# A change to a kernel

A Trainium2 kernel in raw Bass. Each change is traced through the code before it is run; then its result is given, and at the end why.

## The inputs

From the reference program:

~~~python
D_MODEL = 1024
BATCH = 1
SEQ = 256
DEPTH = 2
GRID_W = 64
CTX_LEN = 256
N_MOD = 9
D_FF = 2816
EPS = 1e-6
ROPE_BASE = 10000.0
RET_WIDTH = D_MODEL // 2
RET_HEADS = 4
RET_HEAD_DIM = RET_WIDTH // RET_HEADS
RET_CHUNK = 128
S5_WIDTH = D_MODEL - RET_WIDTH
S5_GROUP = 16
S5_GROUPS = S5_WIDTH // S5_GROUP
S5_STATE = 64
S5_DT_MIN = 0.001
S5_DT_MAX = 0.1
AB_IN_WIDTH = 4 * RET_WIDTH + S5_WIDTH
NA_HEADS = 16
NA_HEAD_DIM = D_MODEL // NA_HEADS
NA_KH_MAX = 8
NA_KW = 16
NA_QBLOCK_W = 16
NA_KSPAN_W = 2 * NA_KW
NEG_INF = -1e30
kernel_name = "hybrid_retention_s5_natten_macaron_dit"
~~~

The reference program's inputs, by name, type and shape:

~~~text
x: float32 [1, 256, 1024]
c: float32 [1, 1024]
ctx: float32 [1, 256, 1024]
c_ctx: float32 [1024]
w_mod: float32 [2, 1024, 9216]
b_mod: float32 [2, 9216]
norm_g: float32 [2, 3, 1024]
ffn_w1: float32 [2, 2, 1024, 5632]
ffn_w2: float32 [2, 2, 2816, 1024]
w_in_ab: float32 [1, 1024, 2560]
w_out_ab: float32 [1, 1024, 1024]
ret_decay_logit: float32 [1, 2, 4]
s5_lam_re: float32 [1, 2, 32, 64]
s5_lam_im: float32 [1, 2, 32, 64]
s5_log_dt: float32 [1, 2, 32]
s5_b_re: float32 [1, 2, 32, 64, 16]
s5_b_im: float32 [1, 2, 32, 64, 16]
s5_c_re: float32 [1, 2, 32, 16, 64]
s5_c_im: float32 [1, 2, 32, 16, 64]
s5_d: float32 [1, 512]
s5_glu_w: float32 [1, 512, 512]
s5_glu_b: float32 [1, 512]
na_w_qkv: float32 [1, 1024, 3072]
na_w_o: float32 [1, 1024, 1024]
na_rpb: float32 [1, 16, 15, 31]
final_g: float32 [1024]
~~~

## The kernel

This version passes the check below. Parts that the changes do not touch are left out, as marked.

~~~python
from contextlib import ExitStack
import numpy as np
import concourse.bass as bass
from concourse import mybir
F32 = mybir.dt.float32
F32R = mybir.dt.float32r
ALU = mybir.AluOpType
ACT = mybir.ActivationFunctionType
AX = mybir.AxisListType
P = 128
D = 1024
KT = D // P
# ... lines 13 to 27 left out
SEGMENTS = (
    [(f"ffn0.{s}", n) for s, n in (("up0", 12), ("down0", 8), ("up1", 10), ("down1", 8))]
    + [("s5_in", 2), ("ret_in", 8), ("glu", 2), ("ab_out", 4)]
# ... lines 31 to 35 left out
BASE, SIZE, ORDER = {}, {}, []
_n = 0
for _name, _count in SEGMENTS:
    BASE[_name], SIZE[_name] = _n, _count
# ... lines 40 to 62 left out
C_IDENT, C_SWAP, C_COS, C_SIN, C_STEP, C_WINDOW = 0, 128, 256, 512, 768, 896
C_END = 960
def shape_constants():
    c = np.zeros((P, C_END), np.float32)
    c[:, C_IDENT:C_IDENT + P] = np.eye(P)
# ... lines 68 to 91 left out
def weight_tiles(x):
# ... lines 93 to 104 left out
    put("ret_in", w_in[:8])
    put("glu", column_tiles(x["s5_glu_w"][0], 256))
# ... lines 107 to 112 left out
def laid_out(x):
# ... lines 114 to 129 left out
    skip = np.zeros((32, 16, 32), np.float32)
    skip[np.arange(32), :, np.arange(32)] = x["s5_d"][0].reshape(16, 32).T
    out["s5_skip"] = skip.reshape(32, 512)
    b = np.stack([x["s5_b_re"][0], x["s5_b_im"][0]]).reshape(2, 2, 16, 2, 64, 16)
    out["s5_b"] = b.transpose(3, 4, 0, 2, 1, 5).reshape(P, 1024)
    c = np.stack([x["s5_c_re"][0], x["s5_c_im"][0]]).reshape(2, 2, 16, 2, 16, 64)
    out["s5_c"] = c.transpose(3, 5, 0, 2, 1, 4).reshape(P, 1024)
    out["decay"] = np.repeat(x["ret_decay_logit"][0].reshape(1, 8), P, 0)
    p, hd, r, c = np.ogrid[0:P, 0:NH, 0:6, 0:GRID_W]
    at = hd * RELH * RELW + (5 - p // GRID_W + r) * RELW - 48 + p % GRID_W + c
    rpb = x["na_rpb"].reshape(-1)
    out["na_bias"] = rpb[np.clip(at, 0, rpb.size - 1)].reshape(P, NH * 6 * GRID_W)
    return {n: np.ascontiguousarray(a) for n, a in out.items()}
def program(nc, i, out):
    with ExitStack() as ctx:
        def sem(name):
            return ctx.enter_context(nc.semaphore(name))
        def sbuf(name, shape, dt=F32, scope=ctx):
            return scope.enter_context(nc.sbuf_tensor(name, shape, dt))
        const = sbuf("const", [P, C_END])
        ones = sbuf("ones", [P, P])
# ... lines 151 to 156 stand in the diff
        h = sbuf("h", [P, KT, T])
        a_hi = sbuf("a_hi", [P, KT, T], F32R)
        a_lo = sbuf("a_lo", [P, KT, T], F32R)
        w_raw = sbuf("w_raw", [P, 2, 2048])
        w_hi = sbuf("w_hi", [P, 2, 2048], F32R)
        w_lo = sbuf("w_lo", [P, 2, 2048], F32R)
        columns = sbuf("columns", [P, COLUMNS])
        bias_mod, gains, glu_b = columns[:, C_BIAS:C_GAIN], columns[:, C_GAIN:C_GLU], columns[:, C_GLU:C_COND]
        cond = sbuf("cond", [P, 2, D])
        half_pi = sbuf("half_pi", [P, 1])
        magic = sbuf("magic", [P, 1])
        cond_k = sbuf("cond_k", [P, KT, 2])
        modv = sbuf("modv", [P, 2 * CHUNKS, 2])
        mod_acc = sbuf("mod_acc", [P, 2, 2, 2])
        gain = sbuf("gain", [P, 2, KT])
        sq = sbuf("sq", [P, 2, T])
        sq_acc = sbuf("sq_acc", [P, T])
# ... lines 174 to 181 left out
        ps_sum = bank[3]
# ... lines 183 to 197 left out
        with ExitStack() as even:
# ... lines 199 to 202 left out
            with ExitStack() as s5:
                tcos = sbuf("tcos", [P, 2, 4, P], F32, s5)
                tsin = sbuf("tsin", [P, 2, 4, P], F32, s5)
                wb = sbuf("wb", [P, 4, 2, 4, 32], F32, s5)
                kt = sbuf("kt", [P, 2, 2, P], F32, s5)
# ... lines 208 to 214 left out
                cp = sbuf("cp", [P, 2, 2, 2, 10, 32], F32, s5)
                skip = sbuf("skip", [32, 16, 32], F32, s5)
# ... lines 217 to 246 left out
        hi_ready, lo_ready = sem("hi_ready"), sem("lo_ready")
        pe_done = sem("pe_done")
        ps_free = [sem("ps_free0"), sem("ps_free1")]
        mod_in = [sem("mod_in0"), sem("mod_in1")]
        h_in = [sem(f"h_in{n}") for n in range(KT // 2)]
        start_in = [sem(f"start_in{n}") for n in range(KT)]
        start_even, start_hi, start_lo = sem("start_even"), sem("start_hi"), sem("start_lo")
        start_product, start_copied, start_turned = sem("start_product"), sem("start_copied"), sem("start_turned")
        start_gain = sem("start_gain")
        mod_summed, mod_ready = sem("mod_summed"), sem("mod_ready")
        sil_ready, g_split = sem("sil_ready"), sem("g_split")
        sq_ready, sq_summed = sem("sq_ready"), sem("sq_summed")
        total_ready, std_ready = sem("total_ready"), sem("std_ready")
        rstd_ready, rstd_spread = sem("rstd_ready"), sem("rstd_spread")
        scaled_ready, a_hi_ready = sem("scaled_ready"), sem("a_hi_ready")
        a_ready, gain_ready = sem("a_ready"), sem("gain_ready")
        g_hi_ready, normed_lat = sem("g_hi_ready"), sem("normed_lat")
        dve_chain = sem("dve_chain")
        final_ready = sem("final_ready")
# ... lines 266 to 272 stand in the diff
        na_sem = {n: sem("na_" + n) for n in (
            "bias", "masked", "s", "added", "max", "exp", "recip", "scaled", "turned", "copied", "o",
            "hi", "mix")}
        out_stored = sem("out_stored")
        NORM_OF = (0, 2, 3, 5)
        FFN_T0 = (0, 0, 0, NCTX)
        NORM_T0 = (0, 0, 0, 0, 0, NCTX, NCTX)
        AFTER_NORM = ("ffn0.up0", "s5_in", "ffn1.up0", "ffn2.up0", "na_k", "ffn3.up0")
        def width(segment):
            if "down" in segment:
                return BLOCKS[int(segment[-1])] * P
            return 4 * 256 if segment == "glu" else 2048
        def g_base(segment):
            return 22 * int(segment[3]) + (BLOCKS[0] if segment.endswith("1") else 0)
        def segment_of(n):
            for s in ORDER:
                if BASE[s] <= n < BASE[s] + SIZE[s]:
                    return s
# ... lines 291 to 302 left out
        back = normed[:].rearrange("p n (d r j) -> p n d r j", d=2, r=2)
# ... lines 304 to 329 left out
        def c_products(engine, b, to, x):
            qd = slice(4 * b, 4 * b + 4)
            for n, (p, z) in enumerate(x):
                c = c_in[:, p, qd, :].rearrange("p c (a k) -> p c a k", a=1).broadcast_to([P, 4, 4, 16])
                l = pows[:, z, qd, :].rearrange("p c (n a) -> p c n a", a=1).broadcast_to([P, 4, 4, 16])
                ins = engine.tensor_tensor(to[n].rearrange("p (c n k) -> p c n k", c=4, n=4), c, l, ALU.mult)
            return ins
        def c_combine(engine, b, ri, of, op):
            for g in range(2):
                at = slice(64 * g, 64 * g + 64)
                ins = engine.tensor_tensor(cp[at, b % 2, :, ri, 1:9, 16 * g:16 * g + 16],
# ... lines 341 to 343 left out
        def table(x, pair):
            b, ql = pair // 2, pair % 2
            return x[:, b % 2, 2 * ql:2 * ql + 2, :].rearrange("p d (a j) -> p d a j", a=1).broadcast_to([P, 2, 2, P])
        def mixer_loads(sp, segment):
# ... lines 348 to 350 left out
            if segment == "ret_in":
# ... lines 352 to 354 left out
                sp.dma_start(skip[:].rearrange("p q c -> p (q c)"), i["s5_skip"]).then_inc(s5_sem["skip"], 16)
# ... lines 356 to 364 left out
        def _(sp):
# ... lines 366 to 373 left out
            def fetch_weights(n, size, slot):
                if not early(n, 2):
                    sp.wait_ge(lo_ready, n - 1)
                src = i["tiles"][bass.ds(n, 1), :, 0:size].rearrange("a p c -> (a p) c")
                sp.dma_start(w_raw[:, slot, 0:size], src).then_inc(w_in[slot], 16)
            def body(segment, it, last):
                for slot in range(2):
# ... lines 381 to 383 left out
                    elif not (last and slot):
                        fetch_weights(n + 1, width(segment), 1 - slot)
                    elif segment_of(BASE[segment] + SIZE[segment]):
                        fetch_weights(n + 1, width(segment_of(BASE[segment] + SIZE[segment])), 0)
# ... lines 388 to 395 left out
            sp.dma_start(const[:, C_IDENT:C_IDENT + P], i["const"][:, C_IDENT:C_IDENT + P]).then_inc(ident_in, 16)
# ... lines 397 to 403 left out
            sp.dma_start(const[:, P:C_END], i["const"][:, P:C_END]).then_inc(const_in, 16)
# ... lines 405 to 425 left out
        def _(act):
            def split_hi(n, size, slot):
# ... lines 428 to 430 left out
                nc.scalar.activation(w_hi[:, slot, 0:size], w_raw[:, slot, 0:size], ACT.Copy).then_inc(hi_ready, 1)
            def up(segment):
                t0 = FFN_T0[int(segment[3])]
                opens = segment in AFTER_NORM
                def finish(it, slot):
# ... lines 436 to 439 left out
                    nc.scalar.activation(g, gated[:, slot, t0:T], ACT.Copy).then_inc(g_hi_ready, 1)
                def body(it, last):
                    for slot in range(2):
                        nxt = width(segment) if not (last and slot) else width(segment_of(BASE[segment] + SIZE[segment]))
                        split_hi(BASE[segment] + 2 * it + slot + 1, nxt, 1 - slot)
                        finish(it, slot)
                if opens:
                    split_hi(BASE[segment] + 2, width(segment), 0)
# ... lines 448 to 466 left out
            def down(segment):
# ... lines 468 to 470 left out
                def step(t, slot, first=False):
                    if segment == "ab_out" and t == 0:
                        pass
                    elif not (isinstance(t, int) and t == tiles - 1):
                        split_hi(BASE[segment] + t + 1, width(segment), 1 - slot)
                    elif nxt:
                        split_hi(BASE[segment] + t + 1, width(nxt), 0)
# ... lines 478 to 520 left out
            def begin():
                def start_rows(m):
# ... lines 523 to 525 left out
                    nc.scalar.activation(start_row[:, m % 2, :], bank[m % 2][:, 0:2 * P], ACT.Copy).then_inc(start_copied, 1)
# ... lines 527 to 540 left out
                nc.scalar.activation(w_hi[:, 0, 0:512], w_raw[:, 0, 0:512], ACT.Copy).then_inc(start_hi, 1)
                nc.scalar.activation(w_hi[:, 0, 512:2048], w_raw[:, 0, 512:2048], ACT.Copy).then_inc(hi_ready, 1)
# ... lines 543 to 571 left out
            def mixer0():
                S, R = s5_sem, ret_sem
                base = BASE["ret_in"]
                norm(1)
                for j in range(2):
# ... lines 577 to 579 left out
                    for q in range(0, 2):
                        for s in range(4):
                            ins = nc.scalar.activation(
                                us[32 * s:32 * s + 32, 8 * j + q:8 * j + q + 5:4, :],
                                ps[j][32 * q:32 * q + 32, :, s::4], ACT.Copy)
                    ins.then_inc(S["us_act"], 1)
                def evacuate(j):
                    n = base + j
                    act.wait_ge(pe_done, n + 1)
                    p = ps[j % 2]
                    if j < 4:
                        nc.scalar.activation(qk[:, 2 * j:2 * j + 2, :], p[:, :, :], ACT.Copy).then_inc(R["qk"], 1)
                    elif j < 6:
                        nc.scalar.activation(vtok[:, :, (j - 4) * 256:(j - 3) * 256],
                                             p.rearrange("p a (b c) -> p (a b) c", b=2), ACT.Copy).then_inc(ps_free[j % 2], 1)
                    else:
                        nc.scalar.activation(gs[:, 2 * j - 12:2 * j - 10, :], p[:, :, :], ACT.Silu).then_inc(ps_free[j % 2], 1)
                def angles(b):
                    if b >= 2:
                        act.wait_ge(S["x"], 2 * b - 2)
                    for c in range(4):
                        ins = nc.scalar.activation(tsin[:, b % 2, c, :], const[:, C_STEP:C_STEP + P],
                                                   ACT.Copy, scale=turns[:, 4 * b + c:4 * b + c + 1])
# ... lines 603 to 605 left out
                def present_outputs(b):
# ... lines 607 to 609 left out
                    for ri in range(2):
                        for g in range(2):
                            at = slice(64 * g, 64 * g + 64)
                            ins = nc.scalar.activation(cp[at, b % 2, :, ri, 0::9, 16 * g:16 * g + 16],
                                                       c_in[at, ri, 4 * b:4 * b + 4, :].rearrange("p (q d) k -> p q d k", d=2),
                                                       ACT.Copy, scale=1.0 if ri == 0 else -1.0)
                    ins.then_inc(S["present"], 1)
                def scan_rates(pair):
                    if pair >= 2:
                        act.wait_ge(S["scan"], pair - 1)
                    for d in range(2):
                        ins = nc.scalar.activation(rates[:, pair % 2, d, :, 1:P],
                                                   ones[:, 1:P].rearrange("p (a j) -> p a j", a=1).broadcast_to([P, 2, P - 1]), ACT.Copy,
                                                   scale=r4[:, 2 * pair + d:2 * pair + d + 1])
                    ins.then_inc(S["rates"], 1)
                def sines(b):
                    act.wait_ge(S["frac"], b + 1)
                    nc.scalar.activation(tcos[:, b % 2], tsin[:, b % 2], ACT.Abs).then_inc(S["abs"], 1)
                    act.wait_ge(S["abs"], b + 1)
                    nc.scalar.activation(tsin[:, b % 2], tsin[:, b % 2], ACT.Sin, scale=-TWO_PI)
                    nc.scalar.activation(tcos[:, b % 2], tcos[:, b % 2], ACT.Sin, bias=half_pi[:, 0:1],
                                         scale=-TWO_PI).then_inc(S["tables"], 1)
                def turned(pair):
                    act.wait_ge(S["turned"], pair + 1)
                    nc.scalar.activation(vt[:, pair % 2].rearrange("p a b -> p (a b)"), bank[1 + pair % 2][:],
                                         ACT.Copy).then_inc(S["vt"], 1)
                def kernel_rows(pair):
                    b, ql = pair // 2, pair % 2
                    act.wait_ge(S["kmm"], 2 * b + 2)
# ... lines 639 to 646 stand in the diff
                    act.wait_ge(S["y"], pair + 1)
                    for t in range(4):
                        ins = nc.scalar.activation(y[32 * q:32 * q + 32, m, t::4],
                                                   bank[0][32 * t:32 * t + 32, q * P:(q + 1) * P], ACT.Gelu_apprx_tanh)
                    ins.then_inc(S["gelu"], 1)
                angles(0)
                present_outputs(0)
                scan_rates(0)
                scan_rates(1)
                split_hi(base + 1, 2048, 1)
                sines(0)
                evacuate(0)
                turned(0)
                turned(1)
                def slopes(hd):
                    act.wait_ge(R["loads"], 16)
                    act.wait_ge(R["gam"], 2)
                    act.wait_ge(S["v" if hd == 0 else "y"], 16)
                    nc.scalar.activation(decay_of[hd][:, 0, :], lag[:], ACT.Copy, scale=lg[4][:, 4 + hd:5 + hd]).then_inc(R["slope"], 1)
# ... lines 666 to 671 left out
                def keep(hd):
                    act.wait_ge(R["o"], hd + 1)
                    nc.scalar.activation(hsq[hd], ps_sum[:], ACT.Square).then_inc(R["osq"], 1)
                    nc.scalar.activation(heads[:, hd, :], ps_sum[:], ACT.Copy).then_inc(R["kept"], 1)
                def sigmoids(j):
                    act.wait_ge(pe_done, BASE["glu"] + j + 1)
# ... lines 678 to 681 left out
                for b in range(8):
                    if b:
                        gelu(2 * b - 1)
                    kernel_rows(2 * b)
                    kernel_rows(2 * b + 1)
                    split_hi(base + b + 2, 2048 if b < 6 else width("glu"), b % 2)
# ... lines 688 to 697 left out
                    gelu(2 * b)
# ... lines 699 to 708 left out
                gelu(15)
# ... lines 710 to 723 left out
                for hd in range(4):
                    act.wait_ge(R["mixed"], hd + 1)
                    nc.scalar.activation(a_hi[:, 4 + hd, :], heads[:, hd, :], ACT.Copy).then_inc(R["cast"], 1)
                down("ab_out")
            def mixer1():
                N = na_sem
                norm(4)
                for segment in ("na_k", "na_q", "na_v"):
                    for j in range(4):
# ... lines 733 to 737 left out
                        for m in range(2):
                            if segment == "na_q":
                                ins = nc.scalar.activation(
                                    q_t[:, 2 * j + m, :].rearrange("p (r c) -> p r c", c=GRID_W),
                                    p[:, m, NCTX:T].rearrange("p (r c) -> p r c", c=GRID_W)[:, :, ::-1],
                                    ACT.Copy, scale=0.125)
                            elif segment == "na_k":
                                ins = nc.scalar.activation(k_t[:, 2 * j + m, :], p[:, m, :], ACT.Copy)
                        if segment == "na_v":
                            ins = nc.scalar.activation(v_tok[:, :, j * 256:(j + 1) * 256],
                                                       p[:].rearrange("p a (b c) -> p (a b) c", b=2), ACT.Copy)
# ... lines 749 to 758 left out
                def copy_turned(j):
# ... lines 760 to 763 left out
                    nc.scalar.activation(prob_t[:, at:at + 2, :], ps[1][:, :, :], ACT.Copy).then_inc(N["copied"], 1)
                def high(tile):
                    act.wait_ge(N["o"], 4 * tile + 4)
                    nc.scalar.activation(
                        a_hi[:, tile, NCTX:T].rearrange("p (r c) -> p r c", c=GRID_W),
                        bank[tile % 2][:, 0:NLAT].rearrange("p (r c) -> p r c", c=GRID_W)[:, :, ::-1],
                        ACT.Copy).then_inc(N["hi"], 1)
# ... lines 771 to 792 left out
        def _(dve):
# ... lines 794 to 798 left out
            def split_lo(n, size, slot):
                dve.wait_ge(hi_ready, n + 1)
                nc.vector.tensor_tensor(w_lo[:, slot, 0:size], w_raw[:, slot, 0:size],
                                        w_hi[:, slot, 0:size].bitcast(F32), ALU.subtract).then_inc(lo_ready, 1)
# ... lines 803 to 825 left out
            def up(segment):
# ... lines 827 to 832 left out
                def low(j, slot):
                    dve.wait_ge(g_hi_ready, g_base(segment) + j + 1)
                    hi, lo = [x[:, bass.ds(j, 1), t0:T].rearrange("p a t -> p (a t)") for x in (g_hi, g_lo)]
                    nc.vector.tensor_tensor(lo, gated[:, slot, t0:T], hi.bitcast(F32), ALU.subtract).then_inc(g_split, 1)
                def body(it, last):
                    for slot in range(2):
                        nxt = width(segment) if not (last and slot) else width(segment_of(BASE[segment] + SIZE[segment]))
                        def between():
                            if not early(2 * it + slot, 1):
                                low(2 * it + slot - 1, 1 - slot)
                            split_lo(BASE[segment] + 2 * it + slot + 1, nxt, 1 - slot)
                        mod_beside(segment, it, slot, between)
                        gating(it, slot)
                if opens:
                    split_lo(BASE[segment] + 2, width(segment), 0)
                    gating(0, 0)
                    low(0, 0)
# ... lines 850 to 857 left out
                low(SIZE[segment] - 1, 1)
# ... lines 859 to 867 left out
            def down(segment):
# ... lines 869 to 876 left out
                def body(it, last):
                    for slot in range(2):
                        n = BASE[segment] + 2 * it + slot
                        def between():
                            if not (last and slot):
                                split_lo(n + 1, width(segment), 1 - slot)
                            elif nxt:
                                split_lo(n + 1, width(nxt), 1 - slot)
# ... lines 885 to 895 left out
            def norm(k_norm):
# ... lines 897 to 905 left out
                def scale(k):
                    nc.vector.tensor_tensor(scaled[:, k % 2, t0:T], h[:, k, t0:T], ps_sum[:, t0:T],
# ... lines 908 to 911 left out
                for k in range(KT):
# ... lines 913 to 917 left out
                    nc.vector.tensor_tensor(a_lo[:, k, t0:T], normed[:, k % 2, t0:T], a_hi[:, k, t0:T].bitcast(F32),
                                            ALU.subtract).then_inc(a_ready, 1)
                    if k < KT - 2:
                        scale(k + 2)
                    if k == 1:
                        split_lo(BASE[AFTER_NORM[k_norm]] + 1, 2048, 1)
            def begin():
                def scale(k):
                    nc.vector.tensor_tensor(scaled[:, k % 2, :], h[:, k, :], ps_sum[:], ALU.mult).then_inc(scaled_ready, 1)
# ... lines 927 to 935 left out
                nc.vector.tensor_tensor(w_lo[:, 0, 0:512], w_raw[:, 0, 0:512], w_hi[:, 0, 0:512].bitcast(F32),
                                        ALU.subtract).then_inc(start_lo, 1)
# ... lines 938 to 941 left out
                for k in range(KT):
# ... lines 943 to 954 left out
                    nc.vector.tensor_tensor(a_lo[:, k, :], normed[:, k % 2, :], a_hi[:, k, :].bitcast(F32),
                                            ALU.subtract).then_inc(a_ready, 1)
                    if k < KT - 2:
                        scale(k + 2)
                    if k == 0:
                        dve.wait_ge(hi_ready, 1)
                        nc.vector.tensor_tensor(w_lo[:, 0, 512:2048], w_raw[:, 0, 512:2048], w_hi[:, 0, 512:2048].bitcast(F32),
                                                ALU.subtract).then_inc(lo_ready, 1)
                    if k == 2:
                        split_lo(1, 2048, 1)
            def root_mean(k_norm):
                t0 = NORM_T0[k_norm]
                dve.wait_ge(sq_summed, KT * (k_norm + 1))
                parts = ps_sum[:, 0:4 * (3 if k_norm else KT // 2)].rearrange("p (n t) -> p t n", t=4)
# ... lines 969 to 971 left out
            def prepare(tile):
                S = s5_sem
                mul, add, sub = ALU.mult, ALU.add, ALU.subtract
# ... lines 975 to 981 left out
                def nearest(o, a):
                    ts(o, a, MAGIC, ALU.add)
                    ts(o, o, MAGIC, ALU.subtract)
# ... lines 985 to 1056 left out
                if tile == 5:
# ... lines 1058 to 1068 left out
                    for ri in range(2):
                        nc.vector.tensor_copy(wpows[:, ri, 0::2, ::-1], powers[:, ri, 0, :, 0:4])
                        nc.vector.tensor_copy(wpows[:, ri, 1::2, :], powers[:, ri, 1, :, 0:4])
# ... lines 1072 to 1084 left out
            def mixer0():
                S, R = s5_sem, ret_sem
                mul, add, sub = ALU.mult, ALU.add, ALU.subtract
                base = BASE["ret_in"]
                norm(1)
                for j in range(2):
                    if j:
                        split_lo(BASE["s5_in"] + j + 1, 2048, 1 - j)
# ... lines 1093 to 1100 left out
                def build_w(b):
                    qd = slice(4 * b, 4 * b + 4)
                    bs = [b_in[:, ri, qd, :].rearrange("p c (a k) -> p c a k", a=1).broadcast_to([P, 4, 4, 16])
                          for ri in range(2)]
                    ls = [wpows[:, ri, qd, :].rearrange("p c (n a) -> p c n a", a=1).broadcast_to([P, 4, 4, 16])
                          for ri in range(2)]
# ... lines 1107 to 1113 left out
                    if b:
                        dve.wait_ge(S["kmm"], 2 * b)
                    for ri, op in ((0, sub), (1, add)):
                        for g in range(2):
                            at = slice(64 * g, 64 * g + 64)
                            ins = nc.vector.tensor_tensor(wb[at, :, ri, :, 16 * g:16 * g + 16],
                                                          o[2 * ri][at], o[2 * ri + 1][at], op)
                    ins.then_inc(S["w"], 1)
                def build_c(b):
                    dve.wait_ge(S["w"], b + 1)
                    to = [prod[:, 256 * n:256 * n + 256] for n in range(4)]
                    c_products(nc.vector, b, to, ((0, 0), (1, 1), (0, 1), (1, 0))).then_inc(S["cprod"], 1)
# ... lines 1126 to 1128 left out
                    c_combine(nc.vector, b, 0, to[:2], add)
                    c_combine(nc.vector, b, 1, to[2:], sub).then_inc(S["c"], 1)
# ... lines 1131 to 1134 left out
                def rotate(pair):
# ... lines 1136 to 1145 left out
                    if pair:
                        dve.wait_ge(S["back"], pair)
# ... lines 1148 to 1150 left out
                def turn_back(pair):
                    dve.wait_ge(S["scan"], pair + 1)
                    if pair:
                        dve.wait_ge(S["x"], pair)
                    nc.vector.tensor_tensor(back[:, 0], zs[:], table(tcos, pair), mul)
                    nc.vector.tensor_tensor(back[:, 1], zs[:, :, ::-1, :], table(tsin, pair), mul).then_inc(S["back"], 1)
                    dve.wait_ge(S["back"], pair + 1)
                    if pair >= 2:
                        dve.wait_ge(S["y"], pair - 1)
                    for ri, op in ((0, sub), (1, add)):
                        ins = nc.vector.tensor_tensor(xs[:, pair % 2, :, ri, 1:P + 1], back[:, 0, :, ri, :], back[:, 1, :, ri, :], op)
                    ins.then_inc(S["x"], 1)
                def rope(j):
                    for m in range(2):
                        n = 2 * j + m
                        x, p = qk[:, n, NCTX:T], ps[j % 2][:, m, 0:NLAT]
                        dve.wait_ge(R["swapped"], n + 1)
# ... lines 1168 to 1185 stand in the diff
                        fraction(b + 1)
# ... lines 1187 to 1192 stand in the diff
                    nc.vector.scalar_tensor_tensor(d[:, 0, :], lag[:], lg[3][:, hd:hd + 1], d[:, 0, :], mul,
                                                   ALU.min).then_inc(R["least"], 1)
                    dve.wait_ge(R["cross"], hd + 1)
                    nc.vector.tensor_tensor(d[:, 1, :], d[:, 1, :], cross_of[hd], add)
                    dve.wait_ge(R["exp2"], hd + 1)
                    for t in range(2):
                        at = d[:, 0, 384 * t:384 * t + P]
                        ins = nc.vector.tensor_tensor(at, at, const[:, C_IDENT:C_IDENT + P], add)
                    ins.then_inc(R["mask"], 1)
                def weigh(hd):
                    dve.wait_ge(R["mask"], hd + 1)
                    dve.wait_ge(R["s"], hd + 1)
                    dve.wait_ge(R["o"] if hd else S["y"], hd if hd else 16)
                    d = decay_of[hd].rearrange("p n (t i) -> p n t i", t=2)
                    for t in range(2):
                        nc.vector.scalar_tensor_tensor(scores[:, t, :].rearrange("p (n i) -> p n i", n=2),
                                                       ps_all[:, 2 + t, :].rearrange("p (n i) -> p n i", n=2),
# ... lines 1210 to 1215 left out
                def y_mix(j):
                    dve.wait_ge(ps_free[j], (BASE["glu"] + j) // 2 + 1)
# ... lines 1218 to 1223 left out
                dve.wait_ge(S["gelu"], 16)
                dve.wait_ge(pe_done, BASE["glu"])
# ... lines 1226 to 1231 left out
                split_lo(BASE["glu"] + 1, width("glu"), 1)
# ... lines 1233 to 1237 left out
                split_lo(BASE["ab_out"], 2048, 0)
# ... lines 1239 to 1244 left out
                split_lo(BASE["ab_out"] + 1, 2048, 1)
# ... lines 1246 to 1248 left out
                dve.wait_ge(pe_done, BASE["glu"] + 2)
# ... lines 1250 to 1259 left out
            def pair_down(segment, k_norm, t0):
# ... lines 1261 to 1265 left out
                for j in range(SIZE[segment]):
                    if segment == "ab_out" and j == 0:
                        pass
                    elif j < SIZE[segment] - 1:
                        split_lo(BASE[segment] + j + 1, 2048, 1 - j % 2)
                    else:
                        split_lo(BASE[nxt], width(nxt), 0)
                    residual(BASE[segment] + j, j % 2, 2 * j, 2, t0)
            def mixer1():
# ... lines 1275 to 1277 left out
                window = const[:, C_WINDOW:C_WINDOW + GRID_W].rearrange("p (a c) -> p a c", a=1).broadcast_to([P, 24, GRID_W])
                for x in range(12):
                    if x:
                        split_lo(BASE["na_k"] + x + 1, 2048, (x + 1) % 2)
# ... lines 1282 to 1303 left out
                def low(tile):
                    dve.wait_ge(N["hi"], tile + 1)
                    nc.vector.tensor_tensor(
# ... lines 1307 to 1309 left out
                        ALU.subtract).then_inc(N["mix"], 1)
# ... lines 1311 to 1314 left out
                for j in range(PAIRS):
# ... lines 1316 to 1319 left out
                    if j >= 2 and j % 2 == 0:
                        low(j // 2 - 1)
                low(PAIRS // 2 - 1)
# ... lines 1323 to 1339 left out
            for k in range(KT):
                nc.vector.scalar_tensor_tensor(out_t[:, k, :], h[:, k, NCTX:T], gains[:, 48 + k:49 + k],
                                               ps_sum[:, NCTX:T], ALU.mult, ALU.mult).then_inc(final_ready, 1)
        @block.gpsimd
        def _(pool):
            def add_squares(k_norm):
                t0 = NORM_T0[k_norm]
                pool.wait_ge(sq_summed, KT * k_norm)
                for k in range(1, KT - 2):
                    pool.wait_ge(sq_ready, KT * k_norm + k + 1)
                    if k > 1:
                        pool.wait_ge(sq_summed, KT * k_norm + k)
                    nc.gpsimd.tensor_tensor(sq_acc[:, t0:T], sq[:, 0, t0:T] if k == 1 else sq_acc[:, t0:T],
                                            sq[:, k % 2, t0:T], ALU.add).then_inc(sq_summed, 2 if k == 1 else 1)
            def mixer0():
                S = s5_sem
                add_squares(1)
                pool.wait_ge(S["b"], 2)
                nc.gpsimd.memset(cp[:].rearrange("p a b c d e -> p (a b c d e)"), 0.0)
                nc.gpsimd.memset(stat[:], 0.0)
# ... lines 1360 to 1365 stand in the diff
            nc.gpsimd.memset(half_pi[:], float(np.pi / 2)).then_inc(set_done, 1)
            nc.gpsimd.memset(magic[:], MAGIC).then_inc(set_done, 1)
            for f in range(4):
                if f == 1:
                    mixer0()
                if f == 3:
                    mixer1()
                if f:
                    add_squares(NORM_OF[f])
            add_squares(6)
        @block.tensor
        def _(pe):
            def turn(dst, src, n=P):
                return pe.transpose(dst, src, const[0:n, C_IDENT:C_IDENT + n])
            def three(dst, w, x, start, stop_, before_lo=None):
                pe.matmul(dst, w[1], x[0], start=start, stop=False)
                pe.matmul(dst, w[0], x[0], start=False, stop=False)
# ... lines 1383 to 1385 left out
            def up(segment):
                t0 = FFN_T0[int(segment[3])]
                def body(it):
                    for slot in range(2):
                        pe.wait_ge(lo_ready, BASE[segment] + 2 * it + slot + 1)
                        pe.wait_ge(ps_free[slot], BASE[segment] // 2 + it)
                        w = [x[:, slot].rearrange("p (k h f) -> p k h f", k=KT, h=2) for x in (w_hi, w_lo)]
# ... lines 1393 to 1402 left out
            def down(segment):
# ... lines 1404 to 1406 left out
                with pe.Fori(0, SIZE[segment] // 2) as it:
                    for slot in range(2):
                        pe.wait_ge(lo_ready, BASE[segment] + 2 * it + slot + 1)
                        pe.wait_ge(ps_free[slot], BASE[segment] // 2 + it)
                        pe.wait_ge(g_split, g_end - 2)
                        w = [x[:, slot, 0:K * P].rearrange("p (k f) -> p k f", k=K) for x in (w_hi, w_lo)]
# ... lines 1413 to 1425 left out
            def sums(src, n, t0):
                for t in range(t0 // P, T // P):
                    mm = pe.matmul(ps_sum[:, 4 * n + t:4 * n + t + 1], src[:, t * P:(t + 1) * P], mean_c[:],
                                   start=True, stop=True)
                return mm
            def begin():
# ... lines 1432 to 1447 left out
                def first_products(slot, k):
                    if slot == 0:
                        if k == 0:
                            pe.wait_ge(start_lo, 1)
                        if k == 2:
                            pe.wait_ge(lo_ready, 1)
                        pe.wait_ge(a_hi_ready, k + 1)
                    elif k == 0:
                        pe.wait_ge(lo_ready, 2)
                    w = [x[:, slot].rearrange("p (k h f) -> p k h f", k=KT, h=2) for x in (w_hi, w_lo)]
# ... lines 1458 to 1487 left out
            def spread(k_norm):
                pe.wait_ge(rstd_ready, k_norm + 1)
                for t in range(NORM_T0[k_norm] // P, T // P):
                    mm = pe.matmul(ps_sum[:, t * P:(t + 1) * P], rstd[:, t:t + 1].broadcast_to([P, P]),
                                   const[:, C_IDENT:C_IDENT + P], start=True, stop=True)
                mm.then_inc(rstd_spread, 1)
            def opening(k_norm):
# ... lines 1495 to 1498 left out
                for slot, k in order:
                    if k == 0:
                        pe.wait_ge(lo_ready, n + slot + 1)
# ... lines 1502 to 1505 left out
                    w = [x[:, slot].rearrange("p (k h f) -> p k h f", k=KT, h=2) for x in (w_hi, w_lo)]
# ... lines 1507 to 1512 left out
            def mixer0():
# ... lines 1514 to 1517 left out
                def state_rows(x):
                    return x.rearrange("p n c -> p (n c)")
                def in_scan_order(x, d):
                    return x.rearrange("p (b j) -> p b j", b=2)[:, :, ::-1] if d else x
                def input_tile(j, part):
                    n, slot = BASE["ret_in"] + j, j % 2
                    if part == 0:
                        pe.wait_ge(lo_ready, n + 1)
                        pe.wait_ge(ps_free[slot], n // 2)
                    if j in (4, 5):
                        w = [x[:, slot].rearrange("p (k f) -> p k f", k=KT) for x in (w_hi, w_lo)]
# ... lines 1529 to 1533 left out
                    else:
                        w = [x[:, slot].rearrange("p (k m f) -> p k m f", k=KT, m=2) for x in (w_hi, w_lo)]
# ... lines 1536 to 1540 left out
                        mm.then_inc(pe_done, 1)
                def swaps(j):
                    pe.wait_ge(R["qk"], j + 1)
                    for m in range(2):
                        pe.matmul(ps[j % 2][:, m, 0:NLAT], const[:, C_SWAP:C_SWAP + P], qk[:, 2 * j + m, NCTX:T],
                                  start=True, stop=True).then_inc(R["swapped"], 1)
                def turn_w(pair):
                    ql = pair % 2
                    pe.wait_ge(S["w"], pair // 2 + 1)
                    if pair >= 2:
                        pe.wait_ge(S["rot"], pair - 1)
                    for n in range(4):
                        mm = turn(bank[1 + ql][:, n * P:(n + 1) * P],
                                  wb[:, 2 * ql:2 * ql + 2].rearrange("p d r s c -> p (d r) (s c)")[:, n])
                    mm.then_inc(S["turned"], 1)
                def inputs_to_state(pair):
                    pe.wait_ge(S["vt"], pair + 1)
                    for n in range(4):
# ... lines 1559 to 1582 stand in the diff
                    pe.wait_ge(S["k"], pair + 1)
                    if pair:
                        pe.wait_ge(S["gelu"], pair)
                    pe.matmul(o, kt[:, b % 2, ql, :], us[:, pair, :], start=True, stop=False)
                    pe.wait_ge(S["x"], pair + 1)
                    for d in range(2):
                        for ri in range(2):
                            lhs = state_rows(cp[:, b % 2, ql, ri, 1 + 4 * d:5 + 4 * d])
                            mm = pe.matmul(o, lhs, in_scan_order(xs[:, slot, d, ri, 0:P], d), start=False, stop=(d == 1 and ri == 1))
                    mm.then_inc(S["y"], 1)
                for part in range(2):
                    input_tile(0, part)
                pe.wait_ge(S["pads"], 1)
                turn_w(0)
                turn_w(1)
                inputs_to_state(0)
# ... lines 1599 to 1605 stand in the diff
                    qh, kh = qk[:, hd, :], qk[:, 4 + hd, :]
                    for t in range(2):
                        pe.matmul(ps_all[:, 2 + t, :], kh[:, t * P:(t + 1) * P], qh, start=True, stop=True)
                    for t in range(2):
                        mm = pe.matmul(bank[1][:, t * 256:(t + 1) * 256], kh[:, (2 + t) * P:(3 + t) * P], qh[:, 256:512],
                                       start=True, stop=True)
                    mm.then_inc(R["s"], 1)
                def head_out(hd):
                    pe.wait_ge(R["p"], hd + 1)
                    if hd:
                        pe.wait_ge(R["kept"], hd)
                    for t in (0, 2, 3, 1):
                        b = 0 if t < 2 else 256
                        mm = pe.matmul(ps_sum[:, b:512], vtok[:, t, hd * P:(hd + 1) * P], scores[:, t, b:512],
                                       start=(t == 0), stop=(t == 1))
                    mm.then_inc(R["o"], 1)
                def head_sum(hd):
# ... lines 1623 to 1627 left out
                def head_spread(hd):
# ... lines 1629 to 1631 left out
                    for t in range(4):
                        mm = pe.matmul(spread_to[hd][:, t * P:(t + 1) * P],
                                       hrstd[:, 4 * hd + t:4 * hd + t + 1].broadcast_to([P, P]),
                                       const[:, C_IDENT:C_IDENT + P], start=True, stop=True)
                    mm.then_inc(R["spread"], 1)
                def glu_tile(j):
                    n = BASE["glu"] + j
                    pe.wait_ge(lo_ready, n + 1)
                    w = [x[:, j, 0:1024].rearrange("p (k m f) -> p k m f", k=4, m=2) for x in (w_hi, w_lo)]
# ... lines 1641 to 1645 left out
                def out_tile(j, ks):
                    n = BASE["ab_out"] + j
                    pe.wait_ge(lo_ready, n + 1)
                    pe.wait_ge(ps_free[j], n // 2)
                    w = [x[:, j].rearrange("p (k m f) -> p k m f", k=KT, m=2) for x in (w_hi, w_lo)]
# ... lines 1651 to 1660 left out
                for b in range(8):
                    if b < 4:
                        swaps(b)
                    if b < 7:
                        input_tile(b + 1, 0)
                        turn_w(2 * b + 2)
                    outputs(2 * b)
                    if b < 7:
                        turn_w(2 * b + 3)
                        inputs_to_state(2 * b + 2)
                        input_tile(b + 1, 1)
                        inputs_to_state(2 * b + 3)
                    else:
                        for n in (6, 7):
                            pe.wait_ge(ps_free[n % 2], (BASE["ret_in"] + n) // 2 + 1)
                        pe.wait_ge(R["rope"], 4)
                        pe.wait_ge(S["rot"], 15)
# ... lines 1678 to 1685 stand in the diff
                glu_tile(0)
                head_scores(2)
                head_out(1)
                head_scores(3)
                head_out(2)
                pe.wait_ge(S["rot"], 16)
                pe.wait_ge(S["gelu"], 16)
                glu_tile(1)
                head_out(3)
                pe.wait_ge(R["p"], 4)
                for hd in range(4):
                    head_sum(hd)
                out_tile(0, (4, 5))
                pe.wait_ge(ps_free[1], (BASE["glu"] + 1) // 2 + 1)
                head_spread(0)
                head_spread(1)
                out_tile(0, (6, 7))
# ... lines 1703 to 1710 left out
            def pair_tile_from(segment, j):
                n, slot = BASE[segment] + j, j % 2
                pe.wait_ge(lo_ready, n + 1)
                pe.wait_ge(ps_free[slot], n // 2)
                w = [x[:, slot].rearrange("p (k m f) -> p k m f", k=KT, m=2) for x in (w_hi, w_lo)]
# ... lines 1716 to 1720 left out
            def pair_tile(segment, j, K, at, before=None, t0=0, lat=False):
                n, slot = BASE[segment] + j, j % 2
                pe.wait_ge(lo_ready, n + 1)
                pe.wait_ge(ps_free[slot], n // 2)
                w = [x[:, slot, 0:K * 256].rearrange("p (k m f) -> p k m f", k=K, m=2) for x in (w_hi, w_lo)]
# ... lines 1726 to 1732 left out
            def value_tile(segment, j):
                n, slot = BASE[segment] + j, j % 2
                pe.wait_ge(lo_ready, n + 1)
                pe.wait_ge(ps_free[slot], n // 2)
                w = [x[:, slot].rearrange("p (k f) -> p k f", k=KT) for x in (w_hi, w_lo)]
# ... lines 1738 to 1826 left out
~~~

## The check

Each version is built for the chip and then run in the instruction-level simulator with its race detector on. The run must end, and the outputs must be finite and agree with the reference within bounds. A version can fail by a data race, a semaphore race, a deadlock, NaN or inf, wrong values, a read of memory that it has not written, or a refusal by the build. The simulator fills memory that was never written with NaN and refuses most reads of bytes that still belong to an earlier tile.

## Change 1, to the kernel above

~~~diff
--- before.py
+++ after.py
@@ -151,6 +151,7 @@
         eps = sbuf("eps", [P, 1])
         mean_c = sbuf("mean_c", [P, 1])
         warm = sbuf("warm", [P, 1])
+        told = sbuf("told", [P, 8])
         std = sbuf("std", [P, 4])
         total = sbuf("total", [P, 4])
         rstd = sbuf("rstd", [P, 4])
@@ -266,7 +267,7 @@
         s5_sem = {n: sem("s5_" + n) for n in (
             "rows", "loads", "skip", "act", "tanh", "sin", "b", "pads", "us_act", "wprod", "w", "cprod", "c", "present",
             "ang", "magic", "frac", "abs", "tables", "turned", "vt", "v", "kmm", "k", "rot", "z", "rates", "scan",
-            "back", "x", "y", "gelu")}
+            "back", "x", "y", "gelu", "low")}
         ret_sem = {n: sem("ret_" + n) for n in (
             "loads", "gam_in", "qk", "swapped", "rope", "gam", "exp1", "slope", "least", "cross", "exp2", "mask", "s", "p", "o",
             "osq", "kept", "gated", "sum", "std", "rstd", "spread", "mixed", "cast", "mix", "y_split", "ymix")}
@@ -639,8 +640,9 @@
                     if pair >= 4:
                         act.wait_ge(S["y"], pair - 3)
                     for s in range(4):
-                        at = 224 * ql + 32 * (3 - s)
-                        ins = nc.scalar.activation(kt[32 * s:32 * s + 32, b % 2, ql, :], ps_sum[0:32, at:at + P], ACT.Copy)
+                        at = 32 * (3 - s)
+                        ins = nc.scalar.activation(kt[32 * s:32 * s + 32, b % 2, ql, :],
+                                                   ps_sum[32 * ql:32 * ql + 32, at:at + P], ACT.Copy)
                     ins.then_inc(S["k"], 1)
                 def gelu(pair):
                     m, q = pair // 4, pair % 4
@@ -1168,18 +1170,19 @@
                         nc.vector.tensor_tensor(p, p, const[:, C_SIN:C_SIN + NLAT], mul)
                         link(nc.vector.tensor_tensor(x, x, const[:, C_COS:C_COS + NLAT], mul))
                         nc.vector.tensor_tensor(x, x, p, add).then_inc(R["rope"] if m == 0 else ps_free[j % 2], 1)
+                def low_made(j):
+                    dve.wait_ge(S["low"], j)
+                    nc.vector.memset(told[:, j - 1:j], 0.0).then_inc(lo_ready, 1)
                 dve.wait_ge(S["pads"], 1)
                 build_w(0)
                 fraction(0)
                 build_c(0)
-                split_lo(base + 1, 2048, 1)
+                low_made(1)
                 for b in range(8):
                     rotate(2 * b)
                     turn_back(2 * b)
                     if b < 7:
                         build_w(b + 1)
-                    if b < 7:
-                        split_lo(base + b + 2, 2048 if b < 6 else width("glu"), b % 2)
                     rotate(2 * b + 1)
                     turn_back(2 * b + 1)
                     if b < 7:
@@ -1187,6 +1190,8 @@
                         build_c(b + 1)
                     if b < 4:
                         rope(b)
+                    if b < 7:
+                        low_made(b + 2)
                 def mask(hd):
                     dve.wait_ge(R["slope"], hd + 1)
                     d = decay_of[hd]
@@ -1360,6 +1365,11 @@
                 pool.wait_ge(pe_done, BASE["s5_in"])
                 nc.gpsimd.memset(rates[:, :, :, :, 0:1], 0.0)
                 nc.gpsimd.memset(wb[:].rearrange("p a b c d -> p (a b c d)"), 0.0).then_inc(S["pads"], 1)
+                for j in range(1, 9):
+                    n, size, slot = BASE["ret_in"] + j, 2048 if j < 8 else width("glu"), j % 2
+                    pool.wait_ge(hi_ready, n + 1)
+                    nc.gpsimd.tensor_tensor(w_lo[:, slot, 0:size], w_raw[:, slot, 0:size],
+                                            w_hi[:, slot, 0:size].bitcast(F32), ALU.subtract).then_inc(S["low"], 1)
             def mixer1():
                 add_squares(4)
             nc.gpsimd.memset(cond_pad[:].rearrange("p k c -> p (k c)"), 0.0).then_inc(set_done, 1)
@@ -1559,24 +1569,27 @@
                         mm = pe.matmul(bank[1 + pair % 2][:, n * P:(n + 1) * P], vt[:, pair % 2, n, :], in_scan_order(us[:, pair, :], n // 2),
                                        start=True, stop=True)
                     mm.then_inc(S["v"], 1)
-                def kernel_products(pair):
-                    b, ql = pair // 2, pair % 2
-                    at = 224 * ql
+                def kernel_products(b):
                     pe.wait_ge(S["c"], b + 1)
                     pe.wait_ge(S["present"], b + 1)
                     if b:
                         pe.wait_ge(S["k"], 2 * b)
-                    c = [cp[:, b % 2, ql, ri] for ri in range(2)]
-                    fwd = [wb[:, 2 * ql, ri, 3, :] for ri in range(2)]
-                    bwd = [wb[:, 2 * ql + 1, ri, 0, :] for ri in range(2)]
+                    c = [[cp[:, b % 2, ql, ri] for ri in range(2)] for ql in range(2)]
+                    fwd = [[wb[:, 2 * ql, ri, 3, :] for ri in range(2)] for ql in range(2)]
+                    bwd = [[wb[:, 2 * ql + 1, ri, 0, :] for ri in range(2)] for ql in range(2)]
+                    to = [ps_sum[32 * ql:32 * ql + 32] for ql in range(2)]
                     for ri in range(2):
-                        pe.matmul(ps_sum[0:32, at:at + 96], bwd[ri], state_rows(c[ri][:, 6:9]), start=(ri == 0), stop=(ri == 1))
-                    pe.matmul(ps_sum[0:32, at + 96:at + 224], fwd[0], state_rows(c[0][:, 0:4]), start=True, stop=False)
-                    pe.matmul(ps_sum[0:32, at + 96:at + 224], fwd[1], state_rows(c[1][:, 0:4]), start=False, stop=False)
+                        for ql in range(2):
+                            pe.matmul(to[ql][:, 0:96], bwd[ql][ri], state_rows(c[ql][ri][:, 6:9]), start=(ri == 0), stop=(ri == 1))
                     for ri in range(2):
-                        pe.matmul(ps_sum[0:32, at + 96:at + 128], bwd[ri], c[ri][:, 9, :], start=False, stop=False)
-                    pe.matmul(ps_sum[0:32, at + 96:at + 128], const[0:32, C_IDENT:C_IDENT + 32], skip[:, pair, :],
-                              start=False, stop=True).then_inc(S["kmm"], 1)
+                        for ql in range(2):
+                            pe.matmul(to[ql][:, 96:224], fwd[ql][ri], state_rows(c[ql][ri][:, 0:4]), start=(ri == 0), stop=False)
+                    for ri in range(2):
+                        for ql in range(2):
+                            pe.matmul(to[ql][:, 96:128], bwd[ql][ri], c[ql][ri][:, 9, :], start=False, stop=False)
+                    for ql in range(2):
+                        pe.matmul(to[ql][:, 96:128], const[0:32, C_IDENT:C_IDENT + 32], skip[:, 2 * b + ql, :],
+                                  start=False, stop=True).then_inc(S["kmm"], 1)
                 def outputs(pair):
                     b, ql, slot = pair // 2, pair % 2, pair % 2
                     o = bank[0][:, (pair % 4) * P:(pair % 4) * P + P]
@@ -1599,7 +1612,6 @@
                 inputs_to_state(1)
                 pe.wait_ge(S["skip"], 16)
                 kernel_products(0)
-                kernel_products(1)
                 def head_scores(hd):
                     if hd:
                         pe.wait_ge(R["p"], hd)
@@ -1678,8 +1690,7 @@
                         head_scores(0)
                     outputs(2 * b + 1)
                     if b < 7:
-                        kernel_products(2 * b + 2)
-                        kernel_products(2 * b + 3)
+                        kernel_products(b + 1)
                 head_scores(1)
                 head_out(0)
                 pe.wait_ge(R["y_split"], 1)
~~~

### Trace

1. The diff, hunk by hunk.
 - `told`: new SBUF tile [P, 8] fp32, 32 bytes per partition, outermost scope.
 - `s5_sem`: one more semaphore, `low`.
 - ACT `kernel_rows`: reads `ps_sum[32*ql:32*ql+32, at:at+P]` with `at = 32*(3-s)`, in place of partitions 0-31 at column offset `224*ql`.
 - DVE `mixer0`: `low_made(j)` waits `low >= j`, memsets `told[:, j-1]` and raises `lo_ready`; `split_lo(base+1)` and the in-loop `split_lo(base+b+2)` go; `low_made(b+2)` stands at the end of each trip.
 - Pool `mixer0`: eight subtracts for tiles `ret_in+1` to `+8` into `w_lo`, each raising `low`.
 - PE `kernel_products(b)`: both pairs of a block together, pair `ql` in PSUM quadrant `ql` of `ps_sum`.
 - PE call sites: `kernel_products(0)` once, then `kernel_products(b + 1)` once per trip.

2. Are tile numbers, sizes and slots kept? The removed calls covered base+1 slot 1, then base+b+2 slot `b % 2` for b = 0..6, the last with the glu width. Pool's j = 1..8 gives n = base+1..base+8, slot `j % 2`: 1, 0, 1, ..., 0. Size is 2048 up to j = 7 and `width("glu")` = 1024 at j = 8. `SIZE["ret_in"]` is 8, so base+8 is glu tile 0. All eight match.

3. Does `lo_ready` keep its count? Eight `split_lo` increments go. `low_made(1)` and `low_made(2)` to `low_made(8)` (b = 0..6) add eight, all from DVE in order. The later `split_lo(BASE["glu"] + 1, ...)` raises the next value. `low` has one incrementer, Pool, and one waiter, DVE, with rising thresholds; each threshold j needs the j-th subtract. No second source can meet a wait.

4. Is Pool's write of `w_lo` visible to PE? Pool's subtract carries `.then_inc(S["low"], 1)`; the GPSIMD page of the Trainium skill says such a completion waits until writes have landed for all eight cores. DVE waits for it, then its memset raises `lo_ready`; PE runs `pe.wait_ge(lo_ready, n + 1)`. The chain is complete. Each `told` column is written once and never read.

5. Can Pool overwrite `w_lo` that PE still reads? Pool takes the same gate as the old DVE code, `hi_ready >= n+1`. That increment is ACT's rewrite of `w_hi` in the same slot. The lines that open `split_hi` (428 to 430) are left out. The old DVE subtract carried only `dve.wait_ge(hi_ready, n + 1)`, with no PE wait printed inside it, so protection against PE's reads had to come through ACT or from waits earlier on DVE. For tile base+b+2, the old DVE's nearest earlier wait chains do not cover input_tile(b, 1) plainly, whereas `w_hi` in the same slot is also read by PE until that tile ends, so ACT's own write needs PE finished. That same fact protects `w_lo`, since both halves are read by the tile's matmuls before its `pe_done`.

6. The other reuse directions. `w_raw`: SP runs `sp.wait_ge(lo_ready, n - 1)`, which now implies Pool's subtract of tile n-2. `w_hi`: ACT's rewrite for tile n+2 follows PE's tile n, which waited `lo_ready >= n+1`, hence Pool's read. DVE's later write of slot 1 (glu+1) follows its wait on `low` 7 in `low_made(7)`, so Pool and DVE writes are ordered. These close.

7. Does moving the signal to the end of a trip deadlock? Trip 0: PE's `input_tile(1, 0)` needs `lo_ready >= base+2`, from `low_made(1)` before the DVE loop. That needs ACT's `split_hi(base + 1, ...)`, which precedes `sines(0)`, and Pool past `pads`, which DVE waits for already.
 Middle, b = 3: `input_tile(4, 0)` needs `low_made(4)`, at the end of DVE trip 2 after `rope(2)`. `rope(2)` needs `swaps(2)`, which starts PE trip 2. DVE trip 2's `build_w(3)` needs `kmm >= 6`, from `kernel_products(2)` at the end of PE trip 1; `turn_back(5)` needs `y >= 4`, `outputs(3)`, PE trip 1. Pool's tile base+4 needs ACT trip 2's `split_hi`, after `kernel_rows(5)` (`kmm >= 6`, `y >= 2`) and `gelu(3)` (`y >= 4`), all available by PE trip 1.
 Last, b = 6: `low_made(8)` needs `split_hi(base + 8)` in ACT trip 6, after `kernel_rows(13)`, with `kmm >= 14` from PE trip 5. The glu tile follows the loop. No cycle appears in the printed waits.

8. Does Pool's longer program block something? Its next work is `add_squares(2)`, which waits for squares that ACT makes after the mixer's loop over b, in `down("ab_out")`. The eight subtracts end by DVE trip 6. Shared-port contention only costs time.

9. Are the Pool operands legal? All three are SBUF, [128, size], starting at partition 0, fp32 or fp32r with the bitcast that DVE used. No PSUM is touched. The output is `F32R`, which feeds matmuls; the Trainium skill does not say that GpSimd is barred from it. A little doubt about the build stays here.

10. PSUM accumulation. Do two pairs interleaved in one bank clear each other's bits? The PSUM page of the Trainium skill makes a starting matmul clear the bank only in the 32-partition quadrants written, and says groups in different quadrants are independent. Pair 0 writes partitions 0-31, pair 1 writes 32-63. Within quadrant 1 the order is: `bwd` at 0:96 with start, `bwd` accumulating, closed; `fwd` at 96:224 with start, `fwd` accumulating, two `bwd` into 96:128, then skip with stop. The second start clears 0:96 bits only after that group ended, and data stays. Quadrant 0 runs the same.

11. Operand shapes at partition 32: lhsT [128, 32], output 32 partitions, column tile 32, a legal start. These are fp32, not fp32r. The skip matmul has K = 32 from partition 0 for both operands, so it takes row start 0 and column start 32. TensorE writes to different column tiles may share a bank, and matmuls complete in program order.

12. Do `kernel_rows` get the same values? s = 0: 96:224; s = 3: 0:128. All lie in the written 0:224. Formerly pair 1 held the same columns at +224. `skip[:, 2*b+ql, :]` is the old `skip[:, pair, :]`. The 32-to-32s partition move resembles the `us` copies but is legal on its own terms: both starts are quadrant starts and both sides 32 partitions.

13. `kmm` and reuse of `ps_sum`. Two increments per block come at the end; ACT waits `2*b + 2`, so neither quadrant is read early. PE waits `S["k"] >= 2*b` before block b overwrites both quadrants. For b = 0, `S["c"] >= 1` comes from DVE after its norm reads of the bank. `head_out(0)` follows `weigh`, which waits `y >= 16`, hence `k >= 16`. No collision.

14. Forecast: a pass. The riskiest new access is Pool's write of `w_lo`, closed by `pool.wait_ge(hi_ready, n + 1)` on one side and by `dve.wait_ge(S["low"], j)` before the `lo_ready` increment on the other. Doubt remains over the fp32r output on Pool and the left-out opening of `split_hi`.

Verdict before the run: it passes the check (chance of passing: 84 in 100).

### Result

The version passed the check. It also gave the right result on a Trainium2 chip.

## Why change 1 passed

A near version failed with a semaphore race:

~~~text
SemaphoreRace: Pool (I-6344) increments semaphore 109:lo_ready from 41 to 42 and is not ordered after SP (I-279)'s wait for it >= 41, which can be met by DVE (I-3874) (incremented it to 41) and also by this update: on hardware the wait may pass after either.
~~~

From that version to this one:

~~~diff
--- before.py
+++ after.py
@@ -152,4 +152,5 @@
         mean_c = sbuf("mean_c", [P, 1])
         warm = sbuf("warm", [P, 1])
+        told = sbuf("told", [P, 8])
         std = sbuf("std", [P, 4])
         total = sbuf("total", [P, 4])
@@ -267,5 +268,5 @@
             "rows", "loads", "skip", "act", "tanh", "sin", "b", "pads", "us_act", "wprod", "w", "cprod", "c", "present",
             "ang", "magic", "frac", "abs", "tables", "turned", "vt", "v", "kmm", "k", "rot", "z", "rates", "scan",
-            "back", "x", "y", "gelu")}
+            "back", "x", "y", "gelu", "low")}
         ret_sem = {n: sem("ret_" + n) for n in (
             "loads", "gam_in", "qk", "swapped", "rope", "gam", "exp1", "slope", "least", "cross", "exp2", "mask", "s", "p", "o",
@@ -1170,8 +1171,12 @@
                         link(nc.vector.tensor_tensor(x, x, const[:, C_COS:C_COS + NLAT], mul))
                         nc.vector.tensor_tensor(x, x, p, add).then_inc(R["rope"] if m == 0 else ps_free[j % 2], 1)
+                def low_made(j):
+                    dve.wait_ge(S["low"], j)
+                    nc.vector.memset(told[:, j - 1:j], 0.0).then_inc(lo_ready, 1)
                 dve.wait_ge(S["pads"], 1)
                 build_w(0)
                 fraction(0)
                 build_c(0)
+                low_made(1)
                 for b in range(8):
                     rotate(2 * b)
@@ -1186,4 +1191,6 @@
                     if b < 4:
                         rope(b)
+                    if b < 7:
+                        low_made(b + 2)
                 def mask(hd):
                     dve.wait_ge(R["slope"], hd + 1)
@@ -1363,5 +1370,5 @@
                     pool.wait_ge(hi_ready, n + 1)
                     nc.gpsimd.tensor_tensor(w_lo[:, slot, 0:size], w_raw[:, slot, 0:size],
-                                            w_hi[:, slot, 0:size].bitcast(F32), ALU.subtract).then_inc(lo_ready, 1)
+                                            w_hi[:, slot, 0:size].bitcast(F32), ALU.subtract).then_inc(S["low"], 1)
             def mixer1():
                 add_squares(4)
~~~

The risk lies in moving the low-half subtract to Pool while `lo_ready` is also raised by DVE. In the near version Pool's `tensor_tensor` ended in `.then_inc(lo_ready, 1)`. The message shows DVE (I-3874) raising `lo_ready` to 41, SP (I-279) waiting for at least 41, and Pool (I-6344) raising it to 42 without being ordered after that wait. Pool's increment was ordered neither after that wait nor after DVE's increment to 41, so the wait could be met after either update. The SP wait is likely `sp.wait_ge(lo_ready, n - 1)` in `fetch_weights`.

Here Pool raises only `S["low"]`, and DVE passes the signal on: `dve.wait_ge(S["low"], j)`, then `nc.vector.memset(told[:, j - 1:j], 0.0).then_inc(lo_ready, 1)`. All printed increments of the main weight stream again come from DVE in queue order. The wait keeps the data order too: the memset cannot raise `lo_ready` before Pool's subtract has completed. That a second source without such an order races comes from the message; completion of Pool writes before the semaphore comes from the GPSIMD page.

The PSUM half holds because each pair accumulates in its own 32-partition quadrant, where `first_mm` clears separately.

The trace in hindsight. The forecast was right. Step 3 decided it: eight increments removed, eight added, all on DVE; step 4 tied them to Pool's completed write.

One statement in step 5 is false: that the earlier DVE waits "do not cover input_tile(b, 1) plainly". Just before the removed `split_lo(base + b + 2, ...)`, `build_w(b + 1)` waits for `kmm` at 2b + 2, and PE raises that count in `kernel_products` after `input_tile(b, 1)`. In the new version ACT's `kernel_rows(2 * b + 1)` waits for the same count before `split_hi(base + b + 2, ...)`, so for tiles `ret_in+2` to `ret_in+8` the order that Pool needs stands in printed lines. The step's conclusion holds.

Steps 5 and 6 rested on the left-out opening of `split_hi`, inferring that ACT waits for PE. Step 7 covered the printed waits only. The run settles the doubts about the fp32r output on Pool, and finds no race or deadlock; the chip result was right too.

To carry over. When work moves to another engine under a shared counting semaphore, check that each increment that a wait does not count is still ordered after that wait or after the increments that it counts, and that a relay waits for the moved work's completion before raising the count.
